# A change to a kernel

A Trainium2 kernel in raw Bass. Each change is traced through the code before it is run; then its result is given, and at the end why.

## The inputs

From the reference program:

~~~python
D_MODEL = 1024
BATCH = 1
SEQ = 1024
DEPTH = 1
D_MIX = D_MODEL
D_REC = D_MIX // 2
N_REC_BLOCKS = 8
REC_BLOCK = D_REC // N_REC_BLOCKS
CONV_WIDTH = 4
RGLRU_C = 8.0
D_ATT = D_MIX - D_REC
HEAD_DIM = 64
N_HEADS = D_ATT // HEAD_DIM
Q_BLOCK = 128
D_IN_PROJ = 2 * D_REC + 3 * D_ATT + N_HEADS
N_EXPERTS = 32
TOP_K = 4
D_EXPERT = D_MODEL
SWIGLU_LIMIT = 7.0
SWIGLU_ALPHA = 1.702
EXPERT_BLOCK = 128
EPS = 1e-6
kernel_name = "hybrid_rglru_fox_moe_layer"
_drawn_inputs = setup_inputs
def setup_inputs(seed: int = 0) -> dict:
    key = jax.random.key(seed)
    ks = jax.random.split(key, 24)
    f32 = jnp.float32
    L = DEPTH
    def nrm(k, shape, scale):
        return jax.random.normal(k, shape, f32) * scale
    a0 = jax.random.uniform(ks[9], (L, D_REC), f32, 0.9, 0.999)
    sig = a0 ** (1.0 / RGLRU_C)
    rg_lambda = jnp.log(sig) - jnp.log1p(-sig)
    return {
        "x": nrm(ks[0], (BATCH, SEQ, D_MODEL), 1.0),
        "ln1_w": 1.0 + nrm(ks[1], (L, D_MODEL), 0.02),
        "w_in": nrm(ks[2], (L, D_MODEL, D_IN_PROJ), D_MODEL ** -0.5),
        "conv_w": nrm(ks[3], (L, CONV_WIDTH, D_REC), CONV_WIDTH ** -0.5),
        "conv_b": nrm(ks[4], (L, D_REC), 0.02),
        "w_rg_a": nrm(ks[5], (L, N_REC_BLOCKS, REC_BLOCK, REC_BLOCK), REC_BLOCK ** -0.5),
        "b_rg_a": nrm(ks[6], (L, D_REC), 0.02),
        "w_rg_i": nrm(ks[7], (L, N_REC_BLOCKS, REC_BLOCK, REC_BLOCK), REC_BLOCK ** -0.5),
        "b_rg_i": nrm(ks[8], (L, D_REC), 0.02),
        "rg_lambda": rg_lambda,
        "b_forget": jax.random.uniform(ks[10], (L, N_HEADS), f32, 1.0, 4.0),
        "q_norm_w": 1.0 + nrm(ks[11], (L, HEAD_DIM), 0.02),
        "k_norm_w": 1.0 + nrm(ks[12], (L, HEAD_DIM), 0.02),
        "rec_out_norm_w": 1.0 + nrm(ks[13], (L, D_REC), 0.02),
        "attn_out_norm_w": 1.0 + nrm(ks[14], (L, D_ATT), 0.02),
        "w_out": nrm(ks[15], (L, D_MIX, D_MODEL), D_MIX ** -0.5),
        "ln2_w": 1.0 + nrm(ks[16], (L, D_MODEL), 0.02),
        "w_router": nrm(ks[17], (L, D_MODEL, N_EXPERTS), D_MODEL ** -0.5),
        "b_router": nrm(ks[18], (L, N_EXPERTS), 0.01),
        "w_gate_up": nrm(ks[19], (L, N_EXPERTS, D_MODEL, 2 * D_EXPERT), D_MODEL ** -0.5),
        "b_gate_up": nrm(ks[20], (L, N_EXPERTS, 2 * D_EXPERT), 0.02),
        "w_down": nrm(ks[21], (L, N_EXPERTS, D_EXPERT, D_MODEL), D_EXPERT ** -0.5),
        "b_down": nrm(ks[22], (L, N_EXPERTS, D_MODEL), 0.02),
    }
def setup_inputs(seed=0):
    import zlib
    import numpy as np
    out = dict(_drawn_inputs(seed))
    spreads = {}
    factors = {'b_rg_a': 4.714,
     'b_rg_i': 4.983,
     'q_norm_w': 2.759,
     'k_norm_w': 2.759,
     'b_gate_up': 6.825,
     'b_down': 7.832}
    for name, (base, spread) in spreads.items():
        noise = np.random.default_rng([zlib.crc32(name.encode()), seed]).standard_normal(out[name].shape)
        drawn = base * np.exp(spread * noise) if base else spread * noise
        out[name] = __import__('jax').numpy.asarray(drawn.astype(out[name].dtype))
    for name, factor in factors.items():
        out[name] = (out[name] * factor).astype(out[name].dtype)
    return out
~~~

## The kernel

This version passes the check below. Parts that the changes do not touch are left out, as marked.

~~~python
from contextlib import ExitStack
import concourse.bass as bass
from concourse import mybir
P = 128
D = 1024
S = 1024
T = S // P
KT = D // P
DR = 512
CT = DR // P
H, HD = 8, 64
TAPS = 4
E_, TOPK = 32, 4
CHUNK = 256
NB = CHUNK // P
WIDTHS = (256, 192, 176, 160, 144, 128, 112, 96)
NV = len(WIDTHS)
ITEMS = E_ + TOPK * S // CHUNK
# ... lines 19 to 24 left out
AX = mybir.AxisListType
# ... lines 26 to 35 left out
def stage_a(nc, m, a):
    with ExitStack() as ctx:
# ... lines 38 to 42 left out
        def psum(name, shape):
            return ctx.enter_context(nc.psum_tensor("A_" + name, shape, F32))
# ... lines 45 to 49 left out
        w_hi = [at(f"w_hi{i}", [P, KT, P], F32R, o + 4 * KIB * (3 + i)) for i in range(2)]
# ... lines 51 to 102 left out
        w_in_s = [sem(f"w_in{i}") for i in range(3)]
# ... lines 104 to 131 left out
        def _(sp):
            for t in range(T):
                sp.dma_start(x_rows[:, t, :], a.x[0, t * P:(t + 1) * P, :]).then_inc(x_in[t], 16)
                if t in (3, 6, 7):
                    n = (3, 6, 7).index(t)
                    sp.dma_start(w_st[n][:], a.w_in[0, :, col(n):col(n) + P].rearrange("(k p) n -> p k n", p=P)
                                 ).then_inc(w_in_s[n], 16)
            for n in range(3, NW):
                sp.wait_ge(wlo_s, n - 2)
                sp.dma_start(w_st[n % 3][:], a.w_in[0, :, col(n):col(n) + P].rearrange("(k p) n -> p k n", p=P)
                             ).then_inc(w_in_s[n % 3], 16)
        @block.gpsimd
        def _(pool):
# ... lines 145 to 157 left out
            pool.dma_start(wf_st[:], a.w_in[0, :, 5 * DR:5 * DR + H].rearrange("(k p) n -> p k n", p=P)
# ... lines 159 to 192 left out
        def _(act):
            step = Chain(act, act_step)
            def split_hi(n):
                act.wait_ge(w_in_s[n % 3], 16 * (n // 3 + 1))
                if n < 16:
                    if n >= 2:
                        act.wait_ge(proj_s, n - 1)
                    act.activation(w_hi[n % 2][:], w_st[n % 3][:], ACT.Copy).then_inc(whi_s, 1)
                else:
                    if n == 16:
                        act.wait_ge(rec_s, CT)
                    act.activation(v_hi[:, :, (n - 16) * P:(n - 15) * P], w_st[n % 3][:], ACT.Copy).then_inc(whi_s, 1)
# ... lines 205 to 221 left out
            split_hi(0)
# ... lines 223 to 230 left out
            for g in range(KT, 2 * KT):
                h_part(g)
                if g == KT + 2:
                    split_hi(1)
# ... lines 235 to 251 left out
            for n in range(16):
                act.wait_ge(proj_s, n + 1)
                split_hi(n + 2)
# ... lines 255 to 299 left out
            for n in (18, 19):
                split_hi(n)
# ... lines 302 to 318 left out
        def _(dve):
            step = Chain(dve, dve_step)
            def split_lo(n):
                dve.wait_ge(whi_s, n + 1)
                hi = w_hi[n % 2][:] if n < 16 else v_hi[:, :, (n - 16) * P:(n - 15) * P]
                lo = w_lo[n % 2][:] if n < 16 else v_lo[:, :, (n - 16) * P:(n - 15) * P]
                dve.tensor_tensor(lo, w_st[n % 3][:], f32(hi), ALU.subtract).then_inc(wlo_s, 1)
# ... lines 326 to 362 left out
            split_lo(0)
# ... lines 364 to 371 left out
            split_lo(1)
# ... lines 373 to 405 left out
            for n in range(16):
                split_lo(n + 2)
# ... lines 408 to 451 left out
            split_lo(18)
            split_lo(19)
# ... lines 454 to 471 left out
        def _(pe):
            def three(out, hi, lo, xhi, xlo, first, last):
                pe.matmul(out, hi, xhi, start=first, stop=False)
# ... lines 475 to 490 left out
            def project(n, half, k):
                r = slice(half * 512, (half + 1) * 512)
                return three(p_in[n % 2][:, half, :], w_hi[n % 2][:, k, :], w_lo[n % 2][:, k, :],
# ... lines 494 to 596 left out
def stage_b(nc, m, a):
    with ExitStack() as ctx:
        def at(name, shape, dt, off):
            return nc.alloc_sbuf_tensor_at("B_" + name, shape, dt, offset=m.base + off)
        def sem(name):
            return ctx.enter_context(nc.semaphore("B_" + name))
# ... lines 603 to 847 left out
def stage_c(nc, m, a):
    with ExitStack() as ctx:
        def at(name, shape, dt, off):
            return nc.alloc_sbuf_tensor_at("C_" + name, shape, dt, offset=m.base + off)
        def sem(name):
            return ctx.enter_context(nc.semaphore("C_" + name))
# ... lines 854 to 902 left out
        def _(pool):
            step = Chain(pool, pool_step)
            pool.wait_ge(mix_lo_s, CT)
            for ap, pattern, base, mult in ((m.iota_e, [[1, E_]], 0, 0), (m.iota_lo, [[1, P]], 0, 0),
# ... lines 907 to 910 left out
                                            (m.fulls, [[CHUNK, S // CHUNK]], CHUNK, 0)):
# ... lines 912 to 917 left out
            step(pool.memset(m.limit[:, 0:1], float(CHUNK)))
# ... lines 919 to 947 left out
        def _(dve):
# ... lines 949 to 964 left out
            def logits(t):
# ... lines 966 to 974 left out
                step(dve.tensor_reduce(m.chosen[:, t, :], m.picked[:, q, :].rearrange("p k e -> p e k"), AX.X, ALU.add))
# ... lines 976 to 1047 left out
def stage_d(nc, m, a):
# ... lines 1049 to 1053 left out
    with ExitStack() as ctx:
# ... lines 1055 to 1067 left out
        def sem(name):
            return ctx.enter_context(nc.semaphore("D_" + name))
        ex, esum = at("ex", [P, T, TOPK], F32), at("esum", [P, T], F32)
        cnt, full, rem = (at(n, [P, E_], F32) for n in ("cnt", "full", "rem"))
        four = at("four", [P, S // CHUNK, E_], F32)
# ... lines 1073 to 1101 left out
        def _(sp):
# ... lines 1103 to 1106 left out
            for q in range(NSLOT):
                sp.dma_start(m.w_st[q][:], weights_of(a, e, q)).then_inc(m.w_in[q], 16)
# ... lines 1109 to 1127 left out
        def _(dve):
# ... lines 1129 to 1133 left out
            step(dve.tensor_tensor(four[:], cnt[:].unsqueeze(1).to_broadcast([P, S // CHUNK, E_]),
                                   m.fulls[:].unsqueeze(2).to_broadcast([P, S // CHUNK, E_]), ALU.is_ge))
            step(dve.tensor_reduce(full[:], four[:].rearrange("p q e -> p e q"), AX.X, ALU.add))
            step(dve.scalar_tensor_tensor(out=rem[:], in0=full[:], scalar=-float(CHUNK), in1=cnt[:],
# ... lines 1138 to 1148 left out
            step(dve.tensor_reduce(eid[:], over[:, 0:NV, :].rearrange("p v e -> p (v e)"), AX.X, ALU.add))
# ... lines 1150 to 1152 left out
            step(dve.tensor_scalar(full_rows[:], full[:], float(CHUNK), None, ALU.mult))
            step(dve.tensor_tensor(start[:], upto[:], share[:], ALU.subtract))
            step(dve.tensor_scalar(base_full[:], start[:, 0, :], float(CHUNK), None, ALU.mult))
# ... lines 1156 to 1159 left out
            step(dve.tensor_reduce(jump[:], start[:].rearrange("p v e -> p e v"), AX.X, ALU.add))
            step(dve.scalar_tensor_tensor(out=jump[:], in0=jump[:], scalar=float(CHUNK), in1=base_full[:],
# ... lines 1162 to 1171 left out
            step(dve.tensor_reduce(dest[:], slot_of[:], AX.X, ALU.add))
# ... lines 1173 to 1185 left out
            step(dve.tensor_reduce(esum[:], ex[:], AX.X, ALU.add))
# ... lines 1187 to 1227 left out
NSLOT = 6
# ... lines 1229 to 1235 left out
def stage_e(nc, m, a, fast):
    SW, SX = (2.0 ** 8, 2.0 ** 4) if fast else (1.0, 2.0 ** 12)
# ... lines 1238 to 1240 left out
    tag = "E" if fast else "G"
    NC = 12
    NG = 8
    CW = 256
    RI = 4
    NP = 4
    FREE = 2
    def slot(c):
        return (c // 4) * 2 + c % 2 if c < NG else 4 + (c - NG) // 2
    def part(c):
        return (c // 2) % 2 if c < NG else c % 2
    with ExitStack() as ctx:
        def at(name, shape, dt, off):
            return nc.alloc_sbuf_tensor_at(tag + "_" + name, shape, dt, offset=m.base + off)
        def sem(name):
            return ctx.enter_context(nc.semaphore(tag + "_" + name))
        w_st = m.w_st if fast else [at(f"w_st{i}", [P, KT, 2 * CW], F32, 16 * KIB * i) for i in range(NSLOT)]
        o = 16 * NSLOT
        if fast:
            w_hi = [at(f"w_hi{i}", [P, KT, CW], F16, (o + 4 * i) * KIB) for i in range(RI)]
            w_lo = [at(f"w_lo{i}", [P, KT, CW], F16, (o + 4 * (RI + i)) * KIB) for i in range(RI)]
        o += 8 * RI
        if fast:
            x_hi, x_lo = (at(n, [P, KT, CHUNK], F16, (o + 4 * i) * KIB) for i, n in enumerate(("x_hi", "x_lo")))
        else:
            x_f = at("x_f", [P, KT, CHUNK], F32, o * KIB)
        o += 8
        a_f = at("a_f", [P, KT, CHUNK], F32, o * KIB)
        rows = at("rows", [P, NB, D], F32, 144 * KIB)
        y_t = at("y_t", [P, KT, CHUNK], F32, 152 * KIB)
        y_rows = at("y_rows", [P, NB, D], F32, 160 * KIB)
        gate, sig, up = ([at(f"{n}{i}", [P, 2, CHUNK], F32, (168 + 4 * q + 2 * i) * KIB) for i in range(2)]
# ... lines 1273 to 1277 left out
        total, total_all, peak, peak_min = (at(n, [P, NG], F32, 181 * KIB + 64 * i)
                                            for i, n in enumerate(("total", "total_all", "peak", "peak_min")))
# ... lines 1280 to 1285 left out
        w_in = m.w_in if fast else [sem(f"w_in{i}") for i in range(NSLOT)]
# ... lines 1287 to 1290 left out
        gathered, scattered = m.gathered if fast else sem("gathered"), sem("scattered")
# ... lines 1292 to 1294 left out
        peak_s, fold_s, ln2_in, judge_s, bad_s, bad_mm = (sem(n) for n in (
            "peak_s", "fold_s", "ln2_in", "judge_s", "bad_s", "bad_mm"))
        x_out_s = x_lo_s if fast else x_hi_s
        def staged(c):
            return w_st[slot(c)][:, :, part(c) * CW:(part(c) + 1) * CW]
        def blocks(w):
            return -(-w // P)
        def x_step(w):
            return NP // (2 * blocks(w))
        def by_class(eng, n_items, body):
            if not fast:
                with eng.Fori(0, n_items) as i:
                    body(i, CHUNK)
# ... lines 1308 to 1318 left out
        def count(eng):
            return eng.value_load((m.n_items if fast else m.n_redo)[0:1, 0:1], min_val=1 if fast else 0, max_val=ITEMS - 1)
        def if_any(eng, n_items, body):
            if fast:
# ... lines 1323 to 1328 left out
        def _(sp):
            def load(e, q):
                sp.dma_start(w_st[q][:], weights_of(a, e, q)).then_inc(w_in[q], 16)
            if fast:
                sp.dma_start(ln2[:], a.ln2_w[0].rearrange("(p k) -> p k", k=KT)).then_inc(ln2_in, 16)
            n_items = count(sp)
            def run():
                if fast:
# ... lines 1337 to 1345 left out
                with sp.Fori(0, n_items - 1) as i:
                    e_next = expert(sp, i + 1)
                    if fast:
                        e_later = expert(sp, i + 2)
                        sp.wait_ge(lo_s, NG * i + 7)
                        load(e_next, 2)
                        sp.wait_ge(lo_s, NG * i + 8)
                        load(e_next, 3)
                        sp.wait_ge(lo_s, NG * i + NG + 3)
                        load(e_later, 0)
                        sp.wait_ge(lo_s, NG * i + NG + 4)
                        load(e_later, 1)
                    else:
                        for q, c in enumerate((2, 3, 6, 7)):
                            sp.wait_ge(gu_mm, NG * i + c + 1)
                            load(e_next, q)
                    sp.wait_ge(d_mm, NP * i + 2)
                    load(e_next, 4)
                    sp.wait_ge(d_mm, NP * i + 4)
                    load(e_next, 5)
                once, ahead = sp.snap(16 * n_items), sp.snap(16 * n_items + 16)
                for q in range(NSLOT):
                    sp.wait_ge(w_in[q], ahead if fast and q < 2 else once)
                sp.sem_inc(gone_s, 1)
            if_any(sp, n_items, run)
        @block.gpsimd
        def _(pool):
            def gather(i, k):
                pool.tensor_copy(idx_in[:], m.rows_in[:, bass.ds(i * NB, NB)]).then_inc(idx_s, 1)
                pool.wait_ge(idx_s, k)
                pool.sem_inc(gone_s, 1)
                for b in range(NB):
                    pool.indirect_dma_start(rows[:, b, :], None, m.h2_d, bass.IndirectOffsetOnAxis(ap=idx_in[:, b:b + 1], axis=0),
                                            bounds_check=token_max, oob_is_err=False).then_inc(gathered, 16)
            token_max, row_max = pool.to_reg(S - 1), pool.to_reg(S + CHUNK - 1)
            def send(i):
                pool.wait_ge(y_rows_s, FREE + NP * i + 2)
                pool.sem_inc(gone_s, 1)
                for b in range(NB):
                    pool.indirect_dma_start(m.sum_d, bass.IndirectOffsetOnAxis(ap=idx_out[:, b:b + 1], axis=0),
                                            y_rows[:, b, :], None, bounds_check=row_max, oob_is_err=True,
                                            compute_op=ALU.add).then_inc(scattered, 16)
            n_items = count(pool)
            def run():
                if not fast:
                    pool.dma_start(m.sum_d[0:S, :], m.x2_d).then_inc(restored, 16)
                    pool.wait_ge(restored, 16)
                if fast:
                    pool.sem_inc(cleared, 1)
                    pool.sem_inc(idx_s, 1)
                    pool.sem_inc(gone_s, 1)
                else:
                    pool.memset(rows[:], 0.0).then_inc(cleared, 1)
                    pool.wait_ge(cleared, 1)
                    gather(0, 1)
                pool.iota(idx_out[:], pattern=[[P, NB]], base=S, channel_multiplier=1).then_inc(cleared, 1)
                pool.wait_ge(cleared, 2)
                pool.memset(warm[:], 0.0).then_inc(warm_s, 1)
                pool.wait_ge(warm_s, 1)
                pool.memset(gates[:], 0.0).then_inc(gates_s, 1)
                pool.wait_ge(gates_s, 1)
                pool.memset(y_t[:], 0.0).then_inc(yt_s, FREE)
                pool.wait_ge(yt_s, FREE)
                pool.memset(y_rows[:], 0.0).then_inc(y_rows_s, FREE)
                pool.wait_ge(y_rows_s, FREE)
                pool.sem_inc(gate_s, FREE)
                pool.sem_inc(up_s, FREE)
                pool.wait_ge(x_mm, NP)
                pool.wait_ge(gathered, 16 * NB)
                gather(1, 2)
                def body(i, w):
                    send(i)
                    pool.tensor_copy(gates[:], m.gates[:, bass.ds(i * NB, NB)]).then_inc(gates_s, 1)
                    pool.wait_ge(x_mm, NP * (i + 2))
                    pool.wait_ge(gathered, 16 * NB * (i + 2))
                    gather(i + 2, 2 * i + 3)
                    pool.wait_ge(scattered, 16 * NB * (i + 1))
                    pool.tensor_copy(idx_out[:], m.rows_out[:, bass.ds(i * NB, NB)]).then_inc(idx_s, 1)
                    pool.wait_ge(idx_s, 2 * i + 4)
                by_class(pool, n_items, body)
                send(n_items)
                pool.wait_ge(gathered, 16 * NB * (n_items + 2))
                pool.wait_ge(scattered, 16 * NB * (n_items + 1))
                pool.sem_inc(gone_s, 1)
            if_any(pool, n_items, run)
        @block.scalar
        def _(act):
            def split_hi(c):
                act.activation(w_hi[c % RI][:], staged(c % NG), ACT.Copy, scale=SW).then_inc(hi_s, 1)
            def x_part(i, g, w):
                act.wait_ge(x_mm, NP * i + x_step(w) * (g + 1))
                k0, b = 4 * (g % 2), g // 2
                n = min(w - b * P, P)
                act.activation((x_hi if fast else x_f)[:, k0:k0 + 4, b * P:b * P + n],
                               p_t[g % 2][:].rearrange("p a (b n) -> p (a b) n", n=P)[:, :, 0:n], ACT.Copy, scale=SX
                               ).then_inc(x_hi_s, x_step(w))
            def y_part(i, j, nb):
                act.wait_ge(y_mm, NP * i + (j + 2) % NP + 1)
                if j == 0:
                    act.wait_ge(scattered, 16 * NB * (i + 1))
                act.wait_ge(gates_s, i + (2 if j < 2 else 1))
                for b in range(nb):
                    ins = act.activation(y_rows[:, b, j * CW:(j + 1) * CW], p_t[j % 2][:, b, :], ACT.Copy,
                                         scale=gates[:, b:b + 1])
# ... lines 1450 to 1461 stand in the diff
                        act.activation(sig[j % 2][:, :, 0:w], gate[j % 2][:, :, 0:w], ACT.Sigmoid, scale=ALPHA / S1
                                       ).then_inc(sig_s, 1)
                    def y_bias(j):
                        if j == 0:
                            act.wait_ge(bias_s, i + 1)
                        act.wait_ge(d_mm, NP * i + j + 1)
                        for h in range(2):
                            ins = act.activation(y_t[:, 2 * j + h, 0:w], p_d[j % 2][:, h, 0:w], ACT.Identity,
                                                 bias=bias[:, 16 + 2 * j + h:17 + 2 * j + h], scale=1.0 / S1 / S1)
                        ins.then_inc(yt_s, 1)
                    act.wait_ge(warm_s, i + 1)
                    act.activation(warm[:], warm[:], ACT.Sigmoid).then_inc(warm_s, 1)
                    for c in range(NG):
                        if c % 2 == 1:
                            sigmoid(c // 2)
                        act.wait_ge(gu_mm, NG * i + c + 1)
                        if fast:
                            cc = c + RI
                            act.wait_ge(w_in[slot(cc % NG)], 16 * (i + cc // NG + 1))
                            split_hi(cc)
                        if c < 2:
                            y_part(i, 2 + c, NB)
                    for g in range(2 * blocks(w)):
                        x_part(i + 1, g, w)
                    for j in range(NP):
                        y_bias(j)
                        if j >= 2:
                            y_part(i, j - 2, blocks(w))
                by_class(act, n_items, body)
                y_part(n_items, 2, NB)
                y_part(n_items, 3, NB)
            if_any(act, n_items, run)
        @block.vector
        def _(dve):
            def split_lo(k, c):
                dve.wait_ge(hi_s, k)
                dve.scalar_tensor_tensor(out=w_lo[c % RI][:], in0=staged(c % NG), scalar=SW, in1=w_hi[c % RI][:],
                                         op0=ALU.mult, op1=ALU.subtract,
                                         accum_out=total[:, c % NG:c % NG + 1]).then_inc(lo_s, 1)
                dve.tensor_reduce(peak[:, c % NG:c % NG + 1], w_hi[c % RI][:, :, 0:8], AX.XY, ALU.max,
                                  apply_absolute_value=True).then_inc(peak_s, 1)
            def fold(k):
                dve.wait_ge(fold_s, 2 * k)
                dve.wait_ge(peak_s, NG * k)
                dve.tensor_tensor(total_all[:], total_all[:], total[:], ALU.add).then_inc(fold_s, 1)
                dve.tensor_tensor(peak_min[:], peak_min[:], peak[:], ALU.min).then_inc(fold_s, 1)
            def x_part(i, g, w):
                dve.wait_ge(x_hi_s, NP * i + x_step(w) * (g + 1))
                b = g // 2
                n = min(w - b * P, P)
                for h in range(2):
                    q = 4 * (g % 2) + 2 * h
                    r = (slice(None), slice(q, q + 2), slice(b * P, b * P + n))
                    ins = dve.scalar_tensor_tensor(out=x_lo[r], in0=p_t[g % 2][:, h, :].rearrange("p (b n) -> p b n", n=P)[:, :, 0:n],
                                                   scalar=SX, in1=x_hi[r], op0=ALU.mult, op1=ALU.subtract)
                ins.then_inc(x_lo_s, x_step(w))
            n_items = count(dve)
            def run():
# ... lines 1520 to 1529 stand in the diff
                    of_expert = m.bias[:, bass.ds(e, 1), :].rearrange("p o j -> p (o j)")
                    dve.tensor_scalar(bias[:, 0:8], of_expert[:, 0:8], S1, None, ALU.mult)
                    dve.tensor_scalar(bias[:, 8:16], of_expert[:, 8:16], 1.0, S1, ALU.add, ALU.mult)
                    dve.tensor_copy(bias[:, 16:24], of_expert[:, 16:24]).then_inc(bias_s, 1)
                    def clip_gate(j):
                        if j == 0:
                            dve.wait_ge(bias_s, i + 1)
                        dve.wait_ge(gu_mm, NG * i + 2 * j + 1)
                        for h in range(2):
                            ins = dve.tensor_scalar(gate[j % 2][:, h, 0:w], p_g[j % 2][:, h, 0:w],
                                                    bias[:, 2 * j + h:2 * j + h + 1], S1 * LIMIT, ALU.add, ALU.min)
                        ins.then_inc(gate_s, 1)
                    def gate_times_sig(j):
                        dve.wait_ge(sig_s, NP * i + j + 1)
                        dve.tensor_tensor(gate[j % 2][:, :, 0:w], gate[j % 2][:, :, 0:w], sig[j % 2][:, :, 0:w],
                                          ALU.mult).then_inc(prod_s, 1)
                    def clip_up(j):
                        dve.wait_ge(gu_mm, NG * i + 2 * j + 2)
                        for h in range(2):
                            ins = dve.tensor_scalar(up[j % 2][:, h, 0:w], p_u[j % 2][:, h, 0:w],
                                                    bias[:, 8 + 2 * j + h:9 + 2 * j + h], S1 * (LIMIT + 1.0),
                                                    ALU.add, ALU.min)
                        ins.then_inc(up_s, 1)
                    def product(j):
                        dve.wait_ge(prod_s, NP * i + j + 1)
                        dve.wait_ge(up_s, FREE + NP * i + j + 1)
                        if j == 0:
                            dve.wait_ge(d_mm, NP * i)
                        dve.scalar_tensor_tensor(out=a_f[:, 2 * j:2 * j + 2, 0:w], in0=up[j % 2][:, :, 0:w],
                                                 scalar=S1 * (1.0 - LIMIT), in1=gate[j % 2][:, :, 0:w],
                                                 op0=ALU.max, op1=ALU.mult).then_inc(a_s, 1)
                    for c in range(NG):
                        j = c // 2
                        if c % 2 == 0:
                            clip_gate(j)
                        else:
                            clip_up(j)
                            product(j)
                        if fast:
                            if c == NG - RI:
                                fold(i + 1)
                                dve.wait_ge(fold_s, 2 * (i + 2))
                            split_lo(NG * i + c + RI + 1, c + RI)
                        if c % 2 == 0:
                            gate_times_sig(j)
                    if fast:
                        for g in range(2 * blocks(w)):
                            x_part(i + 1, g, w)
                by_class(dve, n_items, body)
                if fast:
                    def judge(ins, k):
                        ins.then_inc(judge_s, 1)
                        dve.wait_ge(judge_s, k)
                    dve.wait_ge(fold_s, 2 * (n_items + 1))
                    dve.wait_ge(ln2_in, 16)
                    judge(dve.tensor_scalar(total_all[:], total_all[:], 0.0, 0.0, ALU.mult, ALU.is_equal), 1)
                    judge(dve.tensor_reduce(out_of[:, 1:2], peak_min[:], AX.X, ALU.min), 2)
                    judge(dve.tensor_reduce(ln2_peak[:], ln2[:], AX.X, ALU.max, apply_absolute_value=True), 3)
                    judge(dve.tensor_scalar(out_of[:, 2:3], ln2_peak[:], LN_HIGH, None, ALU.is_gt), 4)
                    judge(dve.tensor_scalar(out_of[:, 3:4], ln2_peak[:], LN_LOW, None, ALU.is_lt), 5)
                    judge(dve.tensor_reduce(out_of[:, 0:1], total_all[:], AX.X, ALU.add), 6)
                    judge(dve.tensor_scalar(out_of[:, 0:1], out_of[:, 0:1], NG - 0.5, None, ALU.is_lt), 7)
                    judge(dve.tensor_scalar(out_of[:, 1:2], out_of[:, 1:2], LOW, None, ALU.is_lt), 8)
                    dve.tensor_reduce(ln2_peak[:], out_of[:], AX.X, ALU.add).then_inc(bad_s, 1)
                    dve.wait_ge(bad_mm, 1)
                    judge(dve.tensor_scalar(ln2_peak[0:1, :], p_g[0][0:1, 0, 0:1], 0.5, None, ALU.is_gt), 9)
                    judge(dve.tensor_tensor(m.n_redo[:], ln2_peak[0:1, :], m.n_items[:], ALU.mult), 10)
            if_any(dve, n_items, run)
        @block.tensor
        def _(pe):
            def turn_rows(i, g, w, free):
                if g == 0:
                    pe.wait_ge(gathered, 16 * NB * (i + 1))
                free()
                for q in range(4):
                    k = 4 * (g % 2) + q
                    ins = pe.transpose(p_t[g % 2][:, q // 2, (q % 2) * P:(q % 2 + 1) * P],
                                       rows[:, g // 2, k * P:(k + 1) * P], m.ident[:])
                ins.then_inc(x_mm, x_step(w))
            def turn_y(i, j, w):
                nb = blocks(w)
                if j < 2:
                    pe.wait_ge(yt_s, FREE + NP * i + j + 1)
                    pe.wait_ge(x_out_s, NP * (i + 1) + x_step(w) * (2 * nb - 1 + j))
                else:
                    pe.wait_ge(yt_s, FREE + NP * i + j - 3)
                    pe.wait_ge(y_rows_s, FREE + NP * i + j - 3)
# ... lines 1617 to 1622 left out
            def run():
                for g in range(NP):
                    turn_rows(0, g, CHUNK, lambda: pe.wait_ge(x_out_s, g - 1) if g >= 2 else None)
                def body(i, w):
                    def split_chunk(c, banks):
                        for h in range(2):
                            for k in range(KT):
                                o_ = banks[:, h, 0:w]
                                wh = w_hi[c % RI][:, k, h * P:(h + 1) * P]
                                wl = w_lo[c % RI][:, k, h * P:(h + 1) * P]
# ... lines 1633 to 1638 left out
                    def whole_chunk(c, banks, x, k0=0, k1=KT):
# ... lines 1640 to 1643 left out
                        if k1 == KT:
                            ins.then_inc(gu_mm if c < NG else d_mm, 1)
                    pe.wait_ge(x_out_s, NP * (i + 1))
                    for c in range(NG):
                        j = c // 2
                        pe.wait_ge(gate_s if c % 2 == 0 else up_s, NP * i + j + 1)
                        banks = (p_g if c % 2 == 0 else p_u)[j % 2]
                        if fast:
                            pe.wait_ge(lo_s, NG * i + c + 1)
                            split_chunk(c, banks)
                        else:
                            pe.wait_ge(w_in[slot(c)], 16 * (i + 1))
                            whole_chunk(c, banks, x_f)
                        if c < 2:
                            turn_y(i, 2 + c, CHUNK)
                    for g in range(2):
                        turn_rows(i + 1, g, w, lambda: pe.wait_ge(y_rows_s, FREE + NP * i + 1 + g))
                    for j in range(4):
                        c = NG + j
                        if j < 2:
                            pe.wait_ge(w_in[slot(c)], 16 * (i + 1))
                            pe.wait_ge(yt_s, NP * i + j + 1)
                        if j == 0:
                            pe.wait_ge(a_s, NP * i + 3)
                            whole_chunk(c, p_d[0], a_f, 0, 6)
                            pe.wait_ge(w_in[slot(c + 1)], 16 * (i + 1))
                            pe.wait_ge(yt_s, NP * i + 2)
                            whole_chunk(c + 1, p_d[1], a_f, 0, 6)
                            pe.wait_ge(a_s, NP * i + 4)
                            whole_chunk(c, p_d[0], a_f, 6, KT)
                            for g in range(2, 2 * blocks(w)):
                                turn_rows(i + 1, g, w, lambda: pe.wait_ge(x_out_s, NP * (i + 1) + g - 1))
                        elif j == 1:
                            whole_chunk(c, p_d[1], a_f, 6, KT)
                        else:
                            pe.wait_ge(w_in[slot(c)], 16 * (i + 1))
                            pe.wait_ge(yt_s, NP * i + j + 1)
# ... lines 1681 to 1684 left out
                turn_y(n_items, 2, CHUNK)
                turn_y(n_items, 3, CHUNK)
                if fast:
# ... lines 1688 to 1704 left out
def build(nc, a, stages="ABCDEF"):
# ... lines 1706 to 1726 left out
    m.sum_d = nc.dram_tensor("sum_rows", (S + CHUNK, D), F32).ap()
# ... lines 1728 to 1754 left out
    m.fulls = table("fulls", [P, S // CHUNK], F32)
# ... lines 1756 to 1774 left out
    with ExitStack() as ctx:
        m.w_st = [at(f"E_w_st{q}", [P, KT, 512], F32, 16 * KIB * q) for q in range(NSLOT)]
        m.w_in = [ctx.enter_context(nc.semaphore(f"E_w_in{q}")) for q in range(NSLOT)]
# ... lines 1778 to 1786 left out
_INS = ["x", "ln1_w", "w_in", "conv_w", "conv_b", "w_rg_a", "b_rg_a", "w_rg_i", "b_rg_i", "rg_lambda", "b_forget",
# ... lines 1788 to 1803 left out
~~~

## The check

Each version is built for the chip and then run in the instruction-level simulator with its race detector on. The run must end, and the outputs must be finite and agree with the reference within bounds. A version can fail by a data race, a semaphore race, a deadlock, NaN or inf, wrong values, a read of memory that it has not written, or a refusal by the build. The simulator fills memory that was never written with NaN and refuses most reads of bytes that still belong to an earlier tile.

## Change 1, to the kernel above

~~~diff
--- before.py
+++ after.py
@@ -1450,12 +1450,15 @@
                 ins.then_inc(y_rows_s, 1)
             n_items = count(act)
             def run():
+                for g in range(NP):
+                    x_part(0, g, CHUNK)
+                    if fast and g == 1:
+                        act.wait_ge(w_in[slot(0)], 16)
+                        split_hi(0)
                 if fast:
-                    for c in range(RI):
+                    for c in range(1, RI):
                         act.wait_ge(w_in[slot(c)], 16)
                         split_hi(c)
-                for g in range(NP):
-                    x_part(0, g, CHUNK)
                 def body(i, w):
                     def sigmoid(j):
                         act.wait_ge(gate_s, FREE + NP * i + j + 1)
@@ -1520,10 +1523,10 @@
                 if fast:
                     dve.memset(total_all[:], 0.0).then_inc(fold_s, 1)
                     dve.memset(peak_min[:], 1.0).then_inc(fold_s, 1)
+                    for g in range(NP):
+                        x_part(0, g, CHUNK)
                     for c in range(RI):
                         split_lo(c + 1, c)
-                    for g in range(NP):
-                        x_part(0, g, CHUNK)
                 def body(i, w):
                     e = expert(dve, i)
                     dve.wait_ge(yt_s, FREE + NP * i)
~~~

### Trace

1. Hunk 1 (ACT, `run`): the four `x_part(0, g, CHUNK)` calls move ahead of the weight splits; `split_hi(0)` lands after g == 1, with its `w_in[slot(0)]` wait; the remaining loop covers c = 1..3. Touches `x_hi`, `x_f`, `p_t`, `w_hi`, `x_hi_s`, `hi_s`, `x_mm`. Hunk 2 (DVE, `run`): the four `x_part(0, g, CHUNK)` calls move ahead of `split_lo(c + 1, c)`, c = 0..3. Touches `x_lo`, `p_t`, `w_lo`, `total`, `peak`, `x_lo_s`, `lo_s`, `peak_s`.

2. Counts for CHUNK = 256: `blocks` = 2, `x_step` = 4 // 4 = 1. ACT `x_part(0,g)` waits `x_mm >= g+1` and raises `x_hi_s` by 1; DVE waits `x_hi_s >= g+1` and raises `x_lo_s` by 1.

3. Is there a cycle among PE, ACT and DVE? PE runs `turn_rows(0, g, CHUNK, ...)`: g = 0 waits `gathered >= 32`; g = 2 waits `x_out_s >= 1`, g = 3 waits `x_out_s >= 2`. In fast, `x_out_s` is `x_lo_s`. New order: PE g0, g1 give `x_mm` = 2. ACT x0, x1 give `x_hi_s` = 2. ACT then waits `w_in[0] >= 16` and does `split_hi(0)`. DVE x0 raises `x_lo_s` to 1, x1 to 2, with no need of `hi_s`. PE g2, g3 follow, ACT x2, x3, DVE x2, x3. No wait here points back to a later instruction.

4. Does `split_hi(0)` on ACT depend on anything held up? `w_in[0]` belongs to `m.w_in` in fast; stage D's sync code prints `sp.dma_start(m.w_st[q][:], weights_of(a, e, q)).then_inc(m.w_in[q], 16)` for all six slots, issued before stage E. The wait of 16 needs no work in stage E. It closes.

5. Does the first gather depend on later ACT or DVE work? In fast `m.gathered` is shared and the pool does not call `gather(0, 1)`, so the first rows come from stage D, whose lines are left out; the old ACT also waited for `x_mm` in the prologue. Pool waits `x_mm >= NP`, then gathers rows of item 1; its memsets wait only on its own semaphores. Nothing there needs `hi_s` or `lo_s`.

6. Who waits on `hi_s` and `lo_s`? `split_lo(c+1, c)` waits `hi_s >= c+1`: the increments come in order c = 0, 1, 2, 3, so value k still names chunk k-1. The sync loop waits `lo_s >= 7` at i = 0 for slot 2. What about slots 0 and 1 for the next expert? Those loads sit in the left-out lines 1337 to 1345, presumably behind `lo_s`. `lo_s` reaches 4 from the prologue, once DVE has finished its x parts, and those need only ACT and PE. A wait on `lo_s` of 4 or less there is served.

7. Does the move lose an order? `split_lo` reads `staged` and `w_hi` after `hi_s`; `x_part` on DVE reads `p_t` and `x_hi` after `x_hi_s`. The ACT read of `p_t[g % 2]` precedes the DVE read through `x_hi_s`, so the two do not meet in a PSUM bank. PE's g2 rewrite of `p_t[0]` follows `x_lo_s >= 1`, hence both reads.

8. DVE neighbours: the memsets of `total_all` and `peak_min` are now followed by `x_part`, which touches neither; `fold` waits `fold_s >= 2`. After the prologue, DVE enters the body with `split_lo(3)` just before instead of x3: the body computes `bias` after `yt_s >= FREE`. `split_lo` writes `total[:, 0..3]` and `peak[:, 0..3]`; the fold comes at c = 4, behind `peak_s >= 8`. Does c = 4's fold order reads of `total` against writes? `peak_s >= 8` includes the eighth reduce, issued after the eighth `split_lo`. Same DVE sequence as before.

9. ACT after the prologue: body waits `warm_s >= 1`, then `gu_mm >= 1` at c = 0. PE needs `x_out_s >= 4` and `lo_s >= 1`; both come from the prologue. Then `split_hi(4)` rewrites `w_hi[0]` after `gu_mm >= 1`, and `split_lo(5, 4)` rewrites `w_lo[0]` after `hi_s >= 5`. Closed.

10. Is anything overlaid in memory? `x_hi` sits at (96 + 32) KiB = 128, `x_lo` at 132, `w_hi` from 96 to 112, `w_lo` from 112 to 128, `rows` at 144. All are disjoint; the early writes of `x_hi` and `x_lo` need stage D's earlier users to be done. ACT's first x part waits `x_mm`, raised after PE reads `rows`. In the old order `w_hi` writes came first, at similar times, so stage handover does not rest on the split.

11. The other pass (`fast` false): `if fast and g == 1` is off and the `x_part` loop is unchanged; DVE's block is under `if fast`. Operands are the same instructions as before.

12. Forecast: the riskiest spot is the PE's `x_out_s` wait against ACT's weight wait between g = 1 and g = 2; it closes because `w_in[0]` is filled by stage D's loads and DVE's x parts no longer wait on `hi_s`. A pass is expected.

Verdict before the run: it passes the check (chance of passing: 90 in 100).

### Result

The version failed with a data race.

~~~text
RaceCondition: Single-core race (core 0)
WRITE(E_w_hi0_5515) without proper synchronization with prior op READ(E_w_hi0_5515) which is DVE instruction #640, but this WRITE is only synchronized with DVE instructions through #639.
Prior Instruction I-7485 : DVE TensorReduce out=[dt.float32@E_peak_5541_set:[[8, 128], [1, 1]]] in=[dt.float16@E_w_hi0_5515_set:[[2048, 128], [256, 8], [1, 8]]] op=AluOpType.max axis=AxisListType.XY apply_absolute_value=True  update:S[E_peak_s]++1
Current Instruction I-6485 : ACT Activation wait:S[E_w_in2]>=R[Activation_tmp_6482] out=[dt.float16@E_w_hi0_5515_set:[[2048, 128], [1, 2048]]] in=[dt.float32@E_w_st2_5034_set:[[4096, 128], [512, 8], [1, 256]], 0, 256, 0] func=ActivationFunctionType.Copy  update:S[E_hi_s]++1
~~~

## Trying a fix

The ACT write is `split_hi(4)` in the body at i = 0, c = 0: it refills `w_hi[0]` from `E_w_st2`. The DVE read, #640, is the `peak` reduce of chunk 0. #639 is the subtraction before it, which raises `lo_s`. PE starts chunk 0 on `lo_s >= 1`, and ACT follows through `gu_mm >= 1`, so only #639 is covered. Before hunk 2, DVE's `x_part` calls came after all four reduces, and PE's `x_out_s >= 4` covered them. ACT must therefore learn of the prologue's reduces: `peak_s >= RI` before the body. Waiting there keeps the new order on DVE and PE. Later refills need nothing more: `sigmoid(0)` to `sigmoid(2)` wait for later DVE clips, and later items' first chunks are covered by the `x_part` calls.

~~~diff
--- before.py
+++ after.py
@@ -1460,4 +1460,5 @@
                         act.wait_ge(w_in[slot(c)], 16)
                         split_hi(c)
+                    act.wait_ge(peak_s, RI)
                 def body(i, w):
                     def sigmoid(j):
~~~

The wait orders all four prologue reduces before `split_hi(4)`. It cannot close a cycle: DVE reaches them with `x_hi_s` up to 4 and `hi_s` up to 4, all raised by ACT earlier. The fifth `peak_s` increment needs `hi_s >= 5`, so it comes after the wait. The wait is under `if fast`, so the other pass is unchanged. The remaining risk is another order that the old prologue supplied to a left-out line. Chance of passing: 90 in 100.

The patched version passed the check.

The pass confirms that the added wait closes the reported race; the patched version was not run on a chip. `peak_s >= RI` adds more order than needed: for `split_hi(4)` a count of 1 would do, since `sigmoid(0)` covers the other three prologue reduces. It holds ACT's first body work, the `warm` activation included, behind DVE's splits of chunks 1 to 3. Both hunks' moves stay.

## Why change 1 failed

A signal from one compute instruction on DVE covers that instruction and the DVE instructions issued before it, not those behind it; the message counts order "through" a DVE instruction. So `lo_s >= 1` speaks for the first of the two reads of `w_hi[0]` in `split_lo(1, 0)` only. Before the change the rest came from the place of the `x_part` calls, not from a wait on `peak_s`.

On a chip, PE's chunk must finish between the subtraction and the overwrite, and the small reduce waits on nothing, so a spoiled peak looks unlikely; no semaphore guarantees it (not run).

The trace in hindsight. Step 9 went wrong: "`split_hi(4)` rewrites `w_hi[0]` after `gu_mm >= 1`" was closed without listing every reader of `w_hi[0]`. The printed body shows a second read, `dve.tensor_reduce(peak[...], w_hi[c % RI][:, :, 0:8], ...)`, signalling only `peak_s`, whose one printed wait before the patch was in DVE's own `fold`. Listing what `x_out_s >= NP * (i + 1)` used to imply at i = 0 would have shown the loss.

Step 7 asked whether the move loses an order and named the read of `w_hi` only as coming after `hi_s`; the only overwrite that it followed was that of `p_t`. Step 8 followed `peak` and `total` as outputs, not `w_hi` as the reduce's input. Step 10's remark that the stage handover does not rest on the split was argued from "similar times", which is no order.

Only chunk 0 is exposed: before `split_hi(5)`, ACT runs `sigmoid(0)`, whose `gate_s >= 3` needs DVE's `clip_gate(0)`, behind all four prologue reduces.

To carry over. When instructions that raise a semaphore are moved ahead of other work on the same engine, list the reads and writes, now behind them, that their count used to cover, and check what still orders each of these before its buffer is reused. Where a helper reads a buffer twice, the signal on the first read does not cover the second, which needs some other order before the overwrite.
